# A change to a kernel

A Trainium2 kernel in raw Bass. Each change is traced through the code before it is run; then its result is given, and at the end why.

## The inputs

From the reference program:

~~~python
D_MODEL = 1024
BATCH = 1
SEQ = 256
DEPTH = 1
HEAD_DIM = 64
NSA_HEADS = D_MODEL // 128
NSA_KV_HEADS = 2
NSA_GROUP = NSA_HEADS // NSA_KV_HEADS
CMP_LEN = 32
CMP_STRIDE = 16
CMP_HIDDEN = 4 * HEAD_DIM
SLC_BLOCK = 64
SLC_TOPN = 16
WINDOW = 512
Q_BLOCK = 128
NSA_BRANCHES = 3
POOL_WINDOWS = (2, 4, 8, 16)
POOL_WIDTH = D_MODEL // 4
POOL_GROUP_DIM = POOL_WIDTH // 4
CONV_WIDTH = D_MODEL // 4
CONV_K = 3
N_BRANCHES = 3
NSA_Q_DIM = NSA_HEADS * HEAD_DIM
NSA_KV_DIM = 6 * NSA_KV_HEADS * HEAD_DIM
NSA_GATE_DIM = NSA_HEADS * NSA_BRANCHES
MERGE_GATE_DIM = N_BRANCHES * D_MODEL
IN_SIZES = (NSA_Q_DIM, NSA_KV_DIM, NSA_GATE_DIM, POOL_WIDTH, CONV_WIDTH, CONV_WIDTH, CONV_WIDTH, MERGE_GATE_DIM)
IN_DIM = NSA_Q_DIM + NSA_KV_DIM + NSA_GATE_DIM + POOL_WIDTH + 3 * CONV_WIDTH + MERGE_GATE_DIM
N_EXPERT_GROUPS = 4
EXPERTS_PER_GROUP = 8
N_EXPERTS = N_EXPERT_GROUPS * EXPERTS_PER_GROUP
EXPERT_TOP_K = 2
D_EXPERT = D_MODEL // 4
RMS_EPS = 1e-6
NEG_INF = -1e30
def setup_inputs(seed: int = 0) -> dict:
    key = jax.random.key(seed)
    ks = jax.random.split(key, 24)
    nrm = lambda k, shape, s: jax.random.normal(k, shape, jnp.float32) * s
    L, D = DEPTH, D_MODEL
    return {
        'x': nrm(ks[0], (BATCH, SEQ, D), 1.0),
        'norm1_g': 1.0 + nrm(ks[1], (L, D), 0.02),
        'w_in': nrm(ks[2], (L, D, IN_DIM), D ** -0.5),
        'cmp_pe': nrm(ks[3], (L, 2, CMP_LEN, HEAD_DIM), 0.1),
        'cmp_w1': nrm(ks[4], (L, 2, CMP_LEN * HEAD_DIM, CMP_HIDDEN), (CMP_LEN * HEAD_DIM) ** -0.5),
        'cmp_w2': nrm(ks[5], (L, 2, CMP_HIDDEN, HEAD_DIM), CMP_HIDDEN ** -0.5),
        'w_nsa_proj': nrm(ks[6], (L, NSA_Q_DIM, D), NSA_Q_DIM ** -0.5),
        'pool_w': nrm(ks[7], (L, len(POOL_WINDOWS), POOL_GROUP_DIM, POOL_GROUP_DIM), POOL_GROUP_DIM ** -0.5),
        'pool_scale': 1.0 + nrm(ks[8], (L, POOL_WIDTH), 0.02),
        'w_pool_proj': nrm(ks[9], (L, POOL_WIDTH, D), POOL_WIDTH ** -0.5),
        'conv_w': nrm(ks[10], (L, CONV_K, CONV_WIDTH), CONV_K ** -0.5),
        'w_conv_proj': nrm(ks[11], (L, CONV_WIDTH, D), CONV_WIDTH ** -0.5),
        'w_o': nrm(ks[12], (L, D, D), D ** -0.5),
        'norm2_g': 1.0 + nrm(ks[13], (L, D), 0.02),
        'router_group_w': nrm(ks[14], (L, D, N_EXPERT_GROUPS), D ** -0.5),
        'router_group_b': nrm(ks[15], (L, N_EXPERT_GROUPS), 0.01),
        'router_expert_w': nrm(ks[16], (L, D, N_EXPERTS), D ** -0.5),
        'router_expert_b': nrm(ks[17], (L, N_EXPERTS), 0.01),
        'expert_w1': nrm(ks[18], (L, N_EXPERTS, D, D_EXPERT), D ** -0.5),
        'expert_w3': nrm(ks[19], (L, N_EXPERTS, D, D_EXPERT), D ** -0.5),
        'expert_w2': nrm(ks[20], (L, N_EXPERTS, D_EXPERT, D), D_EXPERT ** -0.5),
        'final_norm_g': 1.0 + nrm(ks[21], (D,), 0.02),
    }
def setup_inputs(seed=0):
    import zlib
    import numpy as np
    out = dict(_drawn_inputs(seed))
    spreads = {}
    factors = {'pool_scale': 4.603,
     'router_group_b': 48.552,
     'router_expert_b': 28.335,
     'final_norm_g': 7.575,
     'cmp_pe': 5.253,
     'norm2_g': 3.387}
    for name, (base, spread) in spreads.items():
        noise = np.random.default_rng([zlib.crc32(name.encode()), seed]).standard_normal(out[name].shape)
        drawn = base * np.exp(spread * noise) if base else spread * noise
        out[name] = __import__('jax').numpy.asarray(drawn.astype(out[name].dtype))
    for name, factor in factors.items():
        out[name] = (out[name] * factor).astype(out[name].dtype)
    return out
~~~

## The kernel

This version passes the check below. Parts that the changes do not touch are left out, as marked.

~~~python
from contextlib import ExitStack
import concourse.bass as bass
from concourse import mybir
ALU = mybir.AluOpType
ACT = mybir.ActivationFunctionType
AX = mybir.AxisListType
F32 = mybir.dt.float32
F32R = mybir.dt.float32r
I32 = mybir.dt.int32
P = 128
D = 1024
T = 256
NT = T // P
KT = D // P
HD = 64
HEADS = 8
KVG = 2
REP = HEADS // KVG
CMP_LEN, CMP_STRIDE = 32, 16
NCMP = T // CMP_STRIDE - CMP_LEN // CMP_STRIDE + 1
POOL_WINDOWS = (2, 4, 8, 16)
PAD = 16
CONV_K = 3
GROUPS, PER_GROUP = 4, 8
NE = GROUPS * PER_GROUP
ROWS = 1 + GROUPS
RC = ROWS * PER_GROUP
HID = D // 4
HT = HID // P
QC = D // 4
NQT = D // QC
CAP = 32
EB = P // CAP
NB = NE // EB
EPS = 1e-6
NEG = -1e30
SLOT = 2048
SLOTS = 24
SINGLES = 6
GATES = HEADS * 3
GELU_C = 0.7978845608028654
(CH_Q, CH_KV, CH_VG, CH_CK, CH_UH, CH_CV, CH_BC, CH_MG) = range(8)
N_G, N_LOOP = 6, 4
CH_NSA = CH_MG + N_G
CH_WO = CH_NSA + 1
N_CHUNKS = CH_WO + 2
VGC = 2 * P + GATES
HALF = D // 2
PROJ = 2 * HALF
SPLITS = [n for n in range(N_CHUNKS) if n not in (CH_CK, CH_CV)]
SLOT_CMP = 0
SLOT_FREE = 4
SLOT_PROJ, SLOT_PROJHI, SLOT_MIX = 7, 8, 9
SET_A, SET_B = 10, 14
SLOT_XLO, SLOT_MERGED, SLOT_O, SLOT_XHI = 18, 19, 20, 21
SLOT_ATT, SLOT_Q = 22, 23
AT = [*range(SLOTS), *range(SLOTS)]
CHUNK_SET = {n: (SET_A, SET_B)[i % 2] for i, n in enumerate(SPLITS)}
NQ1 = KT
NQ2 = NQT
NQ = NQ1 + NQ2
ROUND = 4
NC = ROUND * NQ
ECHUNK = EB * 2 * HID
MAXPASS = T // CAP
HELD = {s: [c for c in range(NC) if AT[c] == s] for s in range(SLOTS)}
def turn(c):
    return HELD[AT[c]].index(c)
def earlier(c):
    return HELD[AT[c]][turn(c) - 1] - (NC if turn(c) == 0 else 0)
PR_G1 = 0
PR_PS = PR_G1 + KT
PR_CW = PR_PS + 2
PR_PE = PR_CW + 2 * CONV_K
PR_G2 = PR_PE + CMP_LEN
PR_N = PR_G2 + KT
K_ID = 0
K_TRI = K_ID + P
K_ONE = K_TRI + P
K_IOTA = K_ONE + P
K_SL = K_IOTA + CAP
K_RK = K_SL + HEADS
K_FOLD = K_RK + PER_GROUP
K_CAP = K_FOLD + 32
K_FOLD2 = K_CAP + MAXPASS
K_CB = K_FOLD2 + RC
K_DIST = K_CB + NT * HEADS * 16
K_CM = K_DIST + 3 * P
K_IC = K_CM + NT * 16
K_N = K_IC + 2 * T
TAKEN = 1024.0
GIVEN = 16
def build(nc, x, params, consts, front, projs, small, wgrp, vecs, routerw, routerb, experts, out):
    with ExitStack() as ctx:
        start = {}
        def sb(name, shape, dt=F32):
            start[name] = (nc.sbuf_base + 31) // 32 * 32
            return ctx.enter_context(nc.sbuf_tensor(name, shape, dt))
        def over(name, shape, base, at=0):
            return nc.alloc_sbuf_tensor_at(name, shape, F32, offset=start[base] + 4 * at)
        def sem(name):
            return ctx.enter_context(nc.semaphore(name))
        bank = [ctx.enter_context(nc.psum_tensor(f"bank{i}", [P, 512], F32)) for i in range(8)]
        h = sb("h", [P, NT, D])
        con = sb("con", [P, K_DIST])
        prm = sb("prm", [P, PR_N])
        ring = sb("ring", [P, SLOTS, SLOT])
        stat = sb("stat", [P, 64])
        part = {s: over(f"part{s}", [P, SLOT], "ring", s * SLOT) for s in range(SET_A, SET_B + 4)}
# ... lines 110 to 147 left out
        PL = PAD + T
# ... lines 149 to 201 left out
        cmask = conf[:, K_CM - K_DIST:K_CM - K_DIST + NT * 16].rearrange("p (t c) -> p t c", c=16)
        icnt = conf[:, K_IC - K_DIST:K_N - K_DIST].rearrange("p (a t) -> p a t", a=2)
        rk8 = con[:, K_RK:K_RK + PER_GROUP]
        fold = con[:, K_FOLD:K_FOLD + 32]
        fold2 = con[:, K_FOLD2:K_FOLD2 + RC]
        steps_of_cap = con[:, K_CAP:K_CAP + MAXPASS]
        x_in = [sem(f"x_in{t}") for t in range(NT)]
        ident_in = sem("ident_in")
        con_in = sem("con_in")
        prm_in = sem("prm_in")
        small_in = sem("small_in")
        vec_in = sem("vec_in")
        first_in = [sem(f"first_in{half}") for half in range(2)]
        chunk_in = {s: sem(f"chunk_in{s}") for s in (0, 1, 2, 3, *range(SET_A, SET_B + 4, 2))}
        proj_in = [sem(f"proj_in{i}") for i in range(2)]
        expert_in = [sem(f"expert_in{i}") for i in range(SLOTS // 2)]
        last_in = sem("last_in")
        single_in = sem("single_in")
        expert_used = sem("expert_used")
        passes_done = sem("passes_done")
        out_done = sem("out_done")
        dve_step = sem("dve_step")
        zeros_set = sem("zeros_set")
        ssq_done = sem("ssq_done")
        rstd_done = sem("rstd_done")
        pool_step = sem("pool_step")
        warm_done = sem("warm_done")
        hi_done = sem("hi_done")
        split_done = sem("split_done")
        scaled = sem("scaled")
        xhi_done = sem("xhi_done")
# ... lines 233 to 329 left out
        def rows(ap):
            return ap.rearrange("p (r e) -> p r e", e=PER_GROUP)
        def of_tile(ap):
            return ap.rearrange("p (t r) -> p t r", t=NT)
        def per_row(ap):
            return ap.unsqueeze(2).to_broadcast([P, NT * ROWS, PER_GROUP])
        def flat(ap):
            n = len(ap.shape) - 1
            names = ["a", "b", "c", "d"][:n]
            return ap.rearrange(f"p {' '.join(names)} -> p ({' '.join(names)})") if n > 1 else ap
        def slot(n, half):
            return (CH_CK, CH_CV).index(n) * 2 + half if n in (CH_CK, CH_CV) else CHUNK_SET[n] + 2 * half
        def raw(n, half):
            return ring[:, slot(n, half)]
        def low(n, half):
            return part[slot(n, half)]
        def high(n, half):
            return part[slot(n, half) + 1]
        def before(n):
            return [m for m in range(n) if slot(m, 0) == slot(n, 0)]
        def splits(n, half):
            return 4 * (half + 1) if n == CH_Q else 8 + 2 * (SPLITS.index(n) - 1) + half + 1
        def q_pair(half, pair):
            return [w[:, 512 * pair:512 * (pair + 1)] for w in (raw(CH_Q, half), high(CH_Q, half), low(CH_Q, half))]
        def floats(n):
            return KT // 2 * VGC if n == CH_VG else SLOT
        def proj(i):
            return ring[:, SLOT_PROJ, (i % 2) * PROJ:(i % 2 + 1) * PROJ]
        def landed(eng, n, half):
            eng.wait_ge(chunk_in[slot(n, half)], 16 * (len(before(n)) + 1))
        def have_high(act, n, half):
            landed(act, n, half)
            c = floats(n)
            nc.scalar.copy(high(n, half)[:, 0:c].bitcast(F32R), raw(n, half)[:, 0:c]).then_inc(hi_done, 1)
        def have_low(dve, n, half):
            c = floats(n)
            dve.wait_ge(hi_done, splits(n, half))
            nc.vector.tensor_tensor(low(n, half)[:, 0:c].bitcast(F32R), raw(n, half)[:, 0:c], high(n, half)[:, 0:c], ALU.subtract).then_inc(split_done, 1)
        def xT(k):
            return bank[(0, 1, 2, 3, 6, 7, 5, 5)[k]][:, (k == 7) * T:((k == 7) + 1) * T]
        def second_out(qt, rows):
            return bank[(0, 3)[qt % 2]][rows, 0:QC]
        def summed(t, qt):
            c = t * QC if qt > 1 else qt * QC
            return bank[4 + t if qt < 2 else 4 + qt][:, c:c + QC]
        block = ctx.enter_context(nc.Block())
        @block.sync
        def _(sp):
# ... lines 378 to 381 left out
                            CH_UH: ((u_full, 1), (h_full, 1)), CH_CV: ((hidp_full, 3), (hidp_full, 4)),
                            CH_BC: ((b_full, 1), (c_full, 1)),
                            CH_NSA: ((y_full, 2 * N_LOOP + NT), (y_full, 2 * N_G))}
            for i in range(N_G):
                last_product[CH_MG + i] = ((g_used, i + 1), (g_full, NT * (i + 1)))
            def front_chunk(n, half):
                if before(n):
                    sp.wait_ge(*last_product[before(n)[-1]][half])
                c = floats(n)
                sp.dma_start(raw(n, half)[:, 0:c], front[n, half, :, 0:c]).then_inc(chunk_in[slot(n, half)], 16)
            def projections(i):
                if i >= 2:
                    sp.wait_ge(y_full, NT * (i - 1))
                sp.dma_start(proj(i), projs[i]).then_inc(proj_in[i % 2], 16)
            def single(c):
                return experts[c // NQ, c % NQ // 2, :, c % 2 * ECHUNK:(c % 2 + 1) * ECHUNK]
            def slots_of(c):
                return ring[:, AT[c]:AT[c] + 2].rearrange("p s c -> p (s c)")
            def early(first, end):
                for c in range(first, end):
                    sp.dma_start(ring[:, c], single(c)).then_inc(expert_in[c // 2], 16)
            sp.dma_start(ident, consts[:, K_ID:K_ID + P]).then_inc(ident_in, 16)
            pieces = front.rearrange("n h p c -> n h (p c)")[CH_Q].rearrange("h (q p c) -> h q p c", q=2, p=P)
            for half in range(2):
                for q, sem_in in ((0, first_in[half]), (1, chunk_in[slot(CH_Q, half)])):
                    sp.dma_start(raw(CH_Q, half)[:, 1024 * q:1024 * (q + 1)], pieces[half, q]).then_inc(sem_in, 16)
            sp.dma_start(con[:, P:], consts[:, P:K_DIST]).then_inc(con_in, 16)
            sp.dma_start(conf[:], consts[:, K_DIST:]).then_inc(con_in, 16)
            front_chunk(CH_KV, 0)
            front_chunk(CH_KV, 1)
            front_chunk(CH_CK, 0)
            front_chunk(CH_CK, 1)
            front_chunk(CH_VG, 0)
            front_chunk(CH_VG, 1)
            front_chunk(CH_CV, 0)
            front_chunk(CH_CV, 1)
# ... lines 418 to 449 left out
            sp.wait_ge(pc_done, 1)
            early(SLOT_Q, SLOTS)
            front_chunk(CH_WO, 0)
            front_chunk(CH_WO, 1)
            sp.wait_ge(oT_done, 2)
            early(SLOT_O, SLOT_XHI)
            front_chunk(CH_WO + 1, 0)
            front_chunk(CH_WO + 1, 1)
            sp.wait_ge(y_full, 2 * N_G)
            early(SLOT_ATT, SLOT_Q)
            sp.wait_ge(wo_used, 1)
            early(SET_A, SET_A + 2)
            sp.wait_ge(tr_full, 2 * NT)
            early(SLOT_MERGED, SLOT_O)
            sp.wait_ge(wo_used, 2)
            early(SET_A + 2, SET_B)
            sp.wait_ge(wo_used, 3)
            early(SET_B, SET_B + 2)
            sp.wait_ge(wo_full, 4)
            early(SET_B + 2, SLOT_MERGED)
            early(SLOT_XHI, SLOT_ATT)
            for c in range(SLOTS, SLOTS + SINGLES):
                sp.wait_ge(expert_used, GIVEN + earlier(c) + 1)
                sp.dma_start(ring[:, AT[c]], single(c)).then_inc(expert_in[AT[c] // 2] if c % 2 else single_in, 16)
            for c in range(SLOTS + SINGLES, NC - 2, 2):
                sp.wait_ge(expert_used, GIVEN + earlier(c + 1) + 1)
                sp.dma_start(slots_of(c), experts[c // NQ, c % NQ // 2]).then_inc(expert_in[AT[c] // 2], 16)
            for c, sem_in in ((NC - 2, expert_in[AT[NC - 2] // 2]), (NC - 1, last_in)):
                sp.wait_ge(expert_used, GIVEN + earlier(c) + 1)
                sp.dma_start(ring[:, AT[c]], single(c)).then_inc(sem_in, 16)
            sp.wait_ge(passes_done, 1)
            passes = sp.value_load(npass[0:1, 0:1], min_val=1, max_val=MAXPASS)
            rounds = experts.rearrange("(r b) q p c -> r b q p c", b=ROUND)
            with sp.Fori(1, passes * (NB // ROUND)) as r:
                for c in range(0, NC - 2, 2):
                    sp.wait_ge(expert_used, r * NC + (GIVEN + earlier(c + 1) + 1))
                    sp.dma_start(slots_of(c), rounds[bass.ds(r % (NB // ROUND), 1), c // NQ, c % NQ // 2]
                                 .rearrange("o p c -> (o p) c")).then_inc(expert_in[AT[c] // 2], 16)
                for c, sem_in in ((NC - 2, expert_in[AT[NC - 2] // 2]), (NC - 1, last_in)):
                    sp.wait_ge(expert_used, r * NC + (GIVEN + earlier(c) + 1))
                    sp.dma_start(ring[:, AT[c]], rounds[bass.ds(r % (NB // ROUND), 1), c // NQ, c % NQ // 2, :, c % 2 * ECHUNK:(c % 2 + 1) * ECHUNK]
                                 .rearrange("o p c -> (o p) c")).then_inc(sem_in, 16)
            sp.wait_ge(expert_used, passes * (NC * NB // ROUND) + (GIVEN - NQ + 2))
            sp.dma_start(fing[:], vecs.to_broadcast([P, D])).then_inc(vec_in, 16)
            for half, t in ((0, 0), (0, 1), (1, 0)):
                c = slice(half * HALF, (half + 1) * HALF)
                sp.wait_ge((dve_fin, act_fin)[t], half + 1)
                sp.dma_start(out[t * P:(t + 1) * P, c], fin[:, t, c]).then_inc(out_done, 16)
            sp.wait_ge(out_done, 16 * 2 * NT)
        @block.gpsimd
        def _(pool):
            nc.gpsimd.memset(upad[:, :, 0:PAD], 0.0).then_inc(zeros_set, 1)
            nc.gpsimd.memset(s2[:, :, 0:PAD], 0.0).then_inc(zeros_set, 1)
            nc.gpsimd.memset(s4[:, :, 0:PAD], 0.0).then_inc(zeros_set, 1)
            nc.gpsimd.memset(zpad[:, :, 0:2], 0.0).then_inc(zeros_set, 1)
            nc.gpsimd.memset(hidT[:], 0.0).then_inc(zeros_set, 1)
# ... lines 506 to 511 left out
            def step(ins):
                steps[0] += 1
                ins.then_inc(pool_step, 1)
                pool.wait_ge(pool_step, steps[0])
            def rstd(col, done):
                nc.gpsimd.tensor_tensor(stat[:, col + 2:col + 4], stat[:, col:col + 2], stat[:, 32:34], ALU.pow).then_inc(done, 1)
            def half_means(first, col, before, done):
                pool.wait_ge(ssq_done, before + NT)
                step(nc.gpsimd.tensor_scalar(stat[:, col:col + 2], stat[:, first:first + 2], EPS, None, ALU.add))
                pool.wait_ge(ssq_done, before + 2 * NT)
                step(nc.gpsimd.tensor_tensor(stat[:, col:col + 2], stat[:, col:col + 2], stat[:, first + 2:first + 4], ALU.add))
                rstd(col, done)
# ... lines 524 to 550 left out
        def _(act):
# ... lines 552 to 561 left out
            def q_high(half, pair):
                if pair < 2:
                    act.wait_ge(first_in[half], 16)
                else:
                    landed(act, CH_Q, half)
                r, hi, lo = q_pair(half, pair)
                nc.scalar.copy(hi.bitcast(F32R), r).then_inc(hi_done, 1)
            def x_high(k):
                act.wait_ge(xT_full, k + 1 if k < 6 else KT)
                nc.scalar.activation(xhi[:, k].bitcast(F32R), xT(k), ACT.Copy,
                                     scale=prm[:, PR_G1 + k:PR_G1 + k + 1]).then_inc(xhi_done, 1)
# ... lines 573 to 616 left out
            def projection_high(i):
                act.wait_ge(proj_in[i % 2], 16 * (i // 2 + 1))
                if i >= 2:
                    act.wait_ge(y_full, NT * (i - 1))
                nc.scalar.copy(projhi[:, i % 2].bitcast(F32R), proj(i)).then_inc(projhi_done, 1)
            projection_high(0)
            def exps(n):
                u = n % 4
                act.wait_ge(s_max, n + 1)
                if n >= 2:
                    act.wait_ge(pT_full, n - 1)
                nc.scalar.activation(sP[:, u % 2, 0:P], sS[:, u % 2, 0:P], ACT.Exp,
                                     bias=smx[:, u % 2, 0:1], accum_out=ssum[:, u, 0:1])
                nc.scalar.activation(sP[:, u % 2, P:3 * P], sS[:, u % 2, P:3 * P], ACT.Exp,
                                     bias=smx[:, u % 2, 1:2], accum_out=ssum[:, u, 1:2]).then_inc(p_done, 1)
            def take_pT(n):
                act.wait_ge(pT_full, n + 1)
                if n >= 2:
                    act.wait_ge(pv_full, n // 2)
                nc.scalar.copy(sPT[n % 2], bank[6][:, 0:3 * P]).then_inc(pT_done, 1)
            def gate_tanh(n, t):
                act.wait_ge(g_full, NT * n + t + 1)
                if n == N_G - 1:
                    act.wait_ge(pv_full, 2 * N_LOOP)
                elif n > 0:
                    act.wait_ge(merge_done, NT * (n - 1) + t + 1)
                else:
                    act.wait_ge(conv_done, 1)
                dst = gates[t + (NT if n == N_G - 1 else 0)]
                nc.scalar.activation(dst, bank[t][:], ACT.Tanh, scale=0.5).then_inc(g_done, 1)
            for i in range(N_LOOP):
# ... lines 648 to 684 left out
            def merged_high(a, t):
                act.wait_ge(tr_full, NT * a + t + 1)
                nc.scalar.copy(mhi[:, 4 * a:4 * a + 4, t * P:(t + 1) * P].bitcast(F32R),
                               bank[(6, 4)[a] + t][:].rearrange("p (k q) -> p k q", q=P)).then_inc(mhi_done, 1)
# ... lines 689 to 695 left out
            def square(n):
                t, half = n % 2, n // 2
                act.wait_ge(h_done, n + 1)
                nc.scalar.activation(bank[n][:], h[:, t, half * 512:(half + 1) * 512], ACT.Square,
                                     scale=D ** -0.5, accum_out=stat[:, 4 + n:5 + n]).then_inc(ssq_done, 1)
            def h2T_part(n):
                act.wait_ge(h2T_full, n + 1)
                nc.scalar.copy(h2T[n], bank[4 + n][:]).then_inc(h2T_done[n // 2], 1)
# ... lines 704 to 715 left out
            def gathered_copy(b):
                act.wait_ge(xg_full, b * 2 + 2)
                for k in range(4):
                    ins = nc.scalar.activation(xgT[:, k], bank[2][:, k * P:(k + 1) * P], ACT.Copy, scale=prm[:, PR_G2 + k:PR_G2 + k + 1])
                ins.then_inc(xg0_done, 1)
            def hidden(after):
                act.wait_ge(hid1_full, after)
                act.wait_ge(cmb_done, after)
                nc.scalar.activation(sl1, bank[0][:, 0:HID], ACT.Silu, scale=rslot).then_inc(silu_done, 1)
                act.wait_ge(hT_full, after)
                nc.scalar.copy(flat(hT), bank[1][:, 0:HT * P]).then_inc(hT_done, 1)
            def second_copy(after, qt):
                act.wait_ge(ye_full, after * NQT + (qt + 1))
                nc.scalar.copy(yN[:, qt * QC:(qt + 1) * QC], second_out(qt, slice(0, P))).then_inc(yn_done, 1)
# ... lines 730 to 741 left out
            def last_square(n, t):
                qt, b = ((1, bank[4 + t][:]), (2, bank[6][:, t * QC:(t + 1) * QC]), (3, bank[7][:, t * QC:(t + 1) * QC]))[n]
                act.wait_ge(comb_done, passes * (NQT * NB) + (qt + 1))
                nc.scalar.activation(last_squares[:, t, (0, 512, 768)[n]:(512, 768, D)[n]], b, ACT.Square,
                                     scale=D ** -0.5, accum_out=stat[:, 12 + NT * n + t:13 + NT * n + t]).then_inc(ssq_done, 1)
# ... lines 747 to 765 left out
        def _(dve):
# ... lines 767 to 769 left out
            def step(ins):
                counted[0] += 1
                ins.then_inc(dve_step, 1)
                dve.wait_ge(dve_step, counted[0])
            def scale_x(t, half):
                dve.wait_ge(rstd_done, t + 1)
                c = slice(half * HALF, (half + 1) * HALF)
                nc.vector.tensor_scalar(xs[:, t, c], h[:, t, c], stat[:, 22 + t:23 + t], None, ALU.mult).then_inc(scaled, 1)
            def q_low(half, pair):
                dve.wait_ge(hi_done, 4 * half + pair + 1)
                r, hi, lo = q_pair(half, pair)
                nc.vector.tensor_tensor(lo.bitcast(F32R), r, hi, ALU.subtract).then_inc(split_done, 1)
            def x_low(k):
                dve.wait_ge(xhi_done, k + 1 if k < 6 else KT)
                nc.vector.scalar_tensor_tensor(xlo[:, k].bitcast(F32R), xT(k), prm[:, PR_G1 + k:PR_G1 + k + 1], xhi[:, k],
                                               ALU.mult, ALU.subtract).then_inc(xnT_done, 1)
# ... lines 786 to 848 left out
            def projection_low(i):
                dve.wait_ge(projhi_done, i + 1)
                nc.vector.tensor_tensor(projlo[:, i % 2].bitcast(F32R), proj(i), projhi[:, i % 2], ALU.subtract).then_inc(proj_split, 1)
            def scores(n):
                i, u = n // 4, n % 4
                g = u % 2
                dve.wait_ge(s_full, n + 1)
                if n >= 2:
                    dve.wait_ge(p_done, n - 1)
                step(nc.vector.scalar_tensor_tensor(sS[:, u % 2], dist, con[:, K_SL + i + g * REP:K_SL + i + g * REP + 1],
                                                    bank[4 + u % 2][:, 0:3 * P], ALU.mult, ALU.add))
                nc.vector.tensor_reduce(smx[:, u % 2, 0:1], sS[:, u % 2, 0:P], AX.X, ALU.max, negate=True)
                nc.vector.tensor_reduce(smx[:, u % 2, 1:2], sS[:, u % 2, P:3 * P], AX.X, ALU.max,
                                        negate=True).then_inc(s_max, 1)
            def weigh(n):
                i, u = n // 4, n % 4
                g, b = u % 2, u // 2
                dve.wait_ge(p_done, n + 1)
                step(nc.vector.reciprocal(coef[:, u], ssum[:, u]))
                gv = gts[:].rearrange("p t (a c) -> p a c t", c=3)[:, i + g * REP, 1 + b]
                step(nc.vector.tensor_tensor(coef[:, u], coef[:, u], gv, ALU.mult))
                nc.vector.tensor_scalar(sP[:, u % 2, 0:P], sP[:, u % 2, 0:P], coef[:, u, 0:1], None, ALU.mult)
                nc.vector.tensor_scalar(sP[:, u % 2, P:3 * P], sP[:, u % 2, P:3 * P], coef[:, u, 1:2], None,
                                        ALU.mult).then_inc(weighed, 1)
            def merge(n, t):
                dve.wait_ge(g_done, NT * n + t + 1)
                dve.wait_ge(y_full, NT * n + t + 1)
                cols = slice(HALF, D) if n in (2, 3, 5) else slice(0, HALF)
                m = merged[:, t, cols]
                gate = gates[t + (NT if n == N_G - 1 else 0)]
                y = bank[(4 if n == N_G - 1 else 2) + t][:]
                if n in (0, 2):
                    nc.vector.scalar_tensor_tensor(m, gate, 1.0, y, ALU.add, ALU.mult).then_inc(merge_done, 1)
                else:
                    step(nc.vector.scalar_tensor_tensor(gate, gate, 1.0, y, ALU.add, ALU.mult))
                    nc.vector.tensor_tensor(m, m, gate, ALU.add).then_inc(merge_done, 1)
            def take_o(i):
                dve.wait_ge(pv_full, 2 * i + 2)
                nc.vector.tensor_copy(oT[:, i], bank[7][:, 0:T]).then_inc(o_read, 1)
# ... lines 888 to 901 left out
            def mixed_pool():
                dve.wait_ge(mix_full, 1)
                for a in range(2):
                    ins = nc.vector.tensor_scalar(poolT[:, a], bank[6][:, a * T:(a + 1) * T],
                                                  prm[:, PR_PS + a:PR_PS + a + 1], 0.5, ALU.mult, ALU.mult)
                ins.then_inc(poolT_done, 1)
            def hidden_read():
                dve.wait_ge(hid_full, 1)
                nc.vector.tensor_copy(hidg[:], bank[7][:, 0:4 * 32].rearrange("p (a c) -> p a c", c=32)[:, :, 0:2 * NCMP]).then_inc(hid_done, 1)
            def gelu_argument():
                dve.wait_ge(hid_done, 1)
                step(nc.vector.tensor_tensor(hidu[:], hidg[:], hidg[:], ALU.mult))
                step(nc.vector.tensor_scalar(hidu[:], hidu[:], 0.044715, 1.0, ALU.mult, ALU.add))
                nc.vector.tensor_tensor(hidu[:], hidu[:], hidg[:], ALU.mult).then_inc(gelu_in, 1)
            def gelu_product():
                dve.wait_ge(tanh_done, 1)
                for g in range(KVG):
                    c = slice(g * NCMP, (g + 1) * NCMP)
                    ins = nc.vector.scalar_tensor_tensor(hidT[:, :, g, 0:NCMP], hidu[:, :, c], 1.0, hidg[:, :, c], ALU.add, ALU.mult)
                ins.then_inc(hidT_done, 1)
# ... lines 922 to 989 left out
            def merged_low(a, t):
                dve.wait_ge(mhi_done, NT * a + t + 1)
                nc.vector.tensor_tensor(mlo[:, 4 * a:4 * a + 4, t * P:(t + 1) * P].bitcast(F32R),
                                        bank[(6, 4)[a] + t][:].rearrange("p (k q) -> p k q", q=P),
                                        mhi[:, 4 * a:4 * a + 4, t * P:(t + 1) * P], ALU.subtract).then_inc(mlo_done, 1)
# ... lines 995 to 1021 left out
            def first_largest(top, gap, key, big, of, vals, inc):
                step(nc.vector.tensor_reduce(top, rows(vals), AX.X, ALU.max))
                ins = nc.vector.tensor_tensor(rows(gap), rows(vals), per_row(top), ALU.subtract)
                if inc:
                    ins.then_inc(sub_done, 1)
                    dve.wait_ge(sub_done, 1)
                else:
                    step(ins)
                step(nc.vector.scalar_tensor_tensor(rows(key), rows(gap), 0.0, rk, ALU.is_equal, ALU.mult))
                step(nc.vector.tensor_reduce(big, rows(key), AX.X, ALU.max))
                step(nc.vector.tensor_tensor(rows(of), rows(key), per_row(big), ALU.is_equal))
# ... lines 1033 to 1049 left out
            def count_passes():
                dve.wait_ge(count_full, 1)
                step(nc.vector.tensor_reduce(pcnt[:, 0:1], bank[0][:, 0:NE], AX.X, ALU.max))
                step(nc.vector.tensor_scalar(pcnt[:, 8:8 + MAXPASS], steps_of_cap, pcnt[:, 0:1], None, ALU.is_lt))
                step(nc.vector.tensor_reduce(pcnt[:, 1:2], pcnt[:, 8:8 + MAXPASS], AX.X, ALU.add))
                step(nc.vector.tensor_scalar(pcnt[:, 2:3], pcnt[:, 1:2], float(NB // ROUND), -1.0, ALU.mult, ALU.add))
                nc.vector.tensor_copy(npass[:], pcnt[:, 1:3]).then_inc(passes_done, 1)
            def select_tokens(of, bb):
                nc.vector.tensor_tensor(sel, iota.unsqueeze(1).unsqueeze(1).to_broadcast([P, NT, EB, CAP]),
                                        of[:, :, bass.ds(bb * EB, EB)].unsqueeze(3).to_broadcast([P, NT, EB, CAP]),
                                        ALU.is_equal).then_inc(sel_step, 1)
            def select_weights(b, bb):
                dve.wait_ge(sel_step, b + 1)
                dve.wait_ge(comb_ready, 1)
                nc.vector.tensor_tensor(selw, sel, comb[:, :, bass.ds(bb * EB, EB)].unsqueeze(3).to_broadcast([P, NT, EB, CAP]),
                                        ALU.mult).then_inc(sel_done, 1)
            def select(b, bb):
                select_tokens(rank, bb)
                select_weights(b, bb)
            def gathered(b):
                dve.wait_ge(xg_full, b * 2 + 2 + 1)
                nc.vector.tensor_tensor(xgT[:, 4:8], bank[2][:].rearrange("p (k s) -> p k s", k=4),
                                        prm[:, PR_G2 + 4:PR_G2 + 8].unsqueeze(2).to_broadcast([P, 4, P]), ALU.mult).then_inc(xg1_done, 1)
                dve.wait_ge(cmb_full, b + 1)
                nc.vector.tensor_copy(rslot, bank[1][:, T:T + 1])
                nc.vector.tensor_copy(cmbT, bank[1][:, 0:T]).then_inc(cmb_done, 1)
            def through(b):
                dve.wait_ge(silu_done, b + 1)
                nc.vector.scalar_tensor_tensor(hN, bank[0][:, HID:2 * HID], rslot, sl1, ALU.mult, ALU.mult).then_inc(hn_done, 1)
# ... lines 1079 to 1100 left out
            def gain(qt, c, sums, squares_done):
                dve.wait_ge(comb_done, passes * (NQT * NB) + (qt + 1))
                dve.wait_ge(ssq_done, squares_done)
                nc.vector.tensor_tensor(fin[:, 1, c], sums, fing[:, c], ALU.mult).then_inc(gained, 1)
# ... lines 1105 to 1118 left out
        def _(pe):
# ... lines 1120 to 1123 left out
            def keep_busy(n, stationary, moving):
                for _ in range(n):
                    mm(bank[7][:, 0:2 * P], stationary, moving, start=True, stop=True)
# ... lines 1127 to 1136 left out
            def product(dst, whi, wlo, ahi, alo, start, stop):
                mm(dst, whi, ahi, start=start, stop=False)
                mm(dst, whi, alo, start=False, stop=False)
                return mm(dst, wlo, ahi, start=False, stop=stop)
            def parts(n, half, c):
                return [w[:, 0:floats(n)].bitcast(F32R).rearrange("p (k c) -> p k c", c=c) for w in (high(n, half), low(n, half))]
            def split(n, half):
                pe.wait_ge(split_done, splits(n, half))
            XH, XL = xhi[:].bitcast(F32R), xlo[:].bitcast(F32R)
            def channels(dst, w, c0, ks=range(KT), last=KT - 1, ahi=XH, alo=XL):
                for k in ks:
                    ins = product(dst, w[0][:, k, c0:c0 + P], w[1][:, k, c0:c0 + P], ahi[:, k], alo[:, k], k == 0, k == last)
                return ins
            def pair(dst, n, half, full):
                split(n, half)
                for a in range(2):
                    ins = channels(dst[:, a * T:(a + 1) * T], parts(n, half, 2 * P), a * P)
                ins.then_inc(full, 1)
# ... lines 1155 to 1177 left out
            def compress(a):
                for half in range(2):
                    landed(pe, (CH_CK, CH_CV)[a], half)
                    w = raw((CH_CK, CH_CV)[a], half).rearrange("p (j c) -> p j c", j=8)
                    for j in range(8):
                        r = slice(32 * (j % 4), 32 * (j % 4) + 32)
                        ins = mm(bank[6 + a][r, 0:2 * P], fpe[:, a, 8 * half + j], w[:, j],
                                 start=(half == 0 and j < 4), stop=(half == 1 and j >= 4))
                    ins.then_inc(hidp_full, 1)
# ... lines 1187 to 1211 left out
            def s_unit(n):
                i, u = n // 4, n % 4
                g, b = u % 2, u // 2
                rows = slice(g * HD, (g + 1) * HD)
                if n >= 2:
                    pe.wait_ge(s_max, n - 1)
                for t in range(NT):
                    ins = mm(bank[4 + u % 2][:, t * P:(t + 1) * P + t * P], qT[rows, i, t * P:(t + 1) * P],
                             kT[rows, b, 0:(t + 1) * P], start=True, stop=True)
                ins.then_inc(s_full, 1)
            def t_unit(n):
                pe.wait_ge(weighed, n + 1)
                if n >= 1:
                    pe.wait_ge(pT_done, n)
                else:
                    pe.wait_ge(poolT_done, 1)
                for c in range(3):
                    ins = nc.tensor.transpose(bank[6][:, c * P:(c + 1) * P], sP[:, n % 2, c * P:(c + 1) * P], ident)
                ins.then_inc(pT_full, 1)
            def pv_units(i, b):
                pe.wait_ge(pT_done, 4 * i + 2 * b + 2)
                if b == 0 and i > 0:
                    pe.wait_ge(o_read, i)
                elif b == 0:
                    pe.wait_ge(hid_done, 1)
                for kt in range(NT):
                    for g in range(KVG):
                        d = slice(g * HD, (g + 1) * HD)
                        q, p = (slice(0, T), slice(0, T)) if kt == 0 else (slice(P, T), slice(2 * P, 3 * P))
                        ins = mm(bank[7][d, q], vN[:, b, kt, d], sPT[g][:, p], start=(b == 0 and kt == 0), stop=(b == 1 and kt == 1))
                ins.then_inc(pv_full, 1)
            def gate(n, half, t):
                split(CH_MG + n, half)
                if half == 0 and n > 0:
                    pe.wait_ge(g_done, NT * (n - 1) + t + 1)
                whi, wlo = parts(CH_MG + n, half, HALF)
# ... lines 1248 to 1253 left out
                if half == 1:
                    ins.then_inc(g_full, 1)
                elif t == NT - 1:
                    ins.then_inc(g_used, 1)
            def mixed_part(n, t):
# ... lines 1259 to 1333 left out
            def nsa(a, t):
# ... lines 1335 to 1340 left out
                OH, OL = ohi.bitcast(F32R), olo.bitcast(F32R)
# ... lines 1342 to 1346 left out
            def merged_turned(a):
                for t in range(NT):
                    pe.wait_ge(merge_done, NT * (N_LOOP + a) + t + 1)
                    for k in range(4):
                        c = (4 * a + k) * P
                        ins = nc.tensor.transpose(bank[(6, 4)[a] + t][:, k * P:(k + 1) * P], merged[:, t, c:c + P], ident)
                    ins.then_inc(tr_full, 1)
            def output(n, k):
                t, half = n % 2, n // 2
                whi, wlo = parts(CH_WO + k // 4, k // 2 % 2, D)
                cols, wc = slice(t * P, (t + 1) * P), slice(half * 512, (half + 1) * 512)
                MH, ML = mhi[:, k].bitcast(F32R), mlo[:, k].bitcast(F32R)
                mm(bank[n][:], MH[:, cols], whi[:, k % 2, wc], start=(k == 0), stop=False)
                mm(bank[n][:], MH[:, cols], wlo[:, k % 2, wc], start=False, stop=False)
                return mm(bank[n][:], ML[:, cols], whi[:, k % 2, wc], start=False, stop=(k == KT - 1))
# ... lines 1362 to 1399 left out
            for qt in (2, 3):
                for t in range(NT):
                    mm(summed(t, qt), ident, h[:, t, qt * QC:(qt + 1) * QC], start=(t == 0), stop=False)
            pe.wait_ge(mask_done, 1)
            mm(bank[1][:, 0:NT * NE], tri, flat(mask), start=True, stop=False)
            mm(bank[1][:, NE:2 * NE], ones, mask[:, 0], start=False, stop=True).then_inc(rank_full, 1)
            for t in range(NT):
                ins = mm(bank[0][:, 0:NE], ones, mask[:, t], start=(t == 0), stop=(t == NT - 1))
            ins.then_inc(count_full, 1)
            def expert(j, q, e):
                return ring[:, AT[j * NQ + q], e * 512:(e + 1) * 512]
            def second_weights(j, qt, ht, e):
                return ring[:, AT[j * NQ + NQ1 + qt], (ht * EB + e) * QC:(ht * EB + e + 1) * QC]
            def have_expert(bb, j, q):
                c = j * NQ + q
                if SLOTS <= c < SLOTS + SINGLES and c % 2 == 0:
                    pe.wait_ge(single_in, 16 * (SINGLES // 2))
                if c == NC - 1:
                    pe.wait_ge(last_in, bb * 16 + 16)
                else:
                    pe.wait_ge(expert_in[AT[c] // 2], bb * (16 * len(HELD[AT[c]])) + 16 * (turn(c) + 2))
            def gather(*ks):
                for k in ks:
                    for t in range(NT):
                        ins = mm(bank[2][:, (k % 4) * P:(k % 4 + 1) * P], h[:, t, k * P:(k + 1) * P],
                                 flat(sel[:, t]), start=(t == 0), stop=(t == NT - 1))
                    if k % 4 == 3:
                        ins.then_inc(xg_full, 1)
            pe.wait_ge(sel_step, 1)
            for k in range(4):
                for t in range(NT):
                    ins = mm(bank[2 + k // 2][:, (k % 2) * P:(k % 2 + 1) * P], h[:, t, k * P:(k + 1) * P],
                             flat(sel[:, t]), start=(t == 0), stop=(t == NT - 1))
                if k % 2:
                    ins.then_inc(xg_full, 1)
            pe.wait_ge(passes_done, 1)
            passes = pe.value_load(npass[0:1, 0:1], min_val=1, max_val=MAXPASS)
            def round_of_blocks(bb, last):
                for j in range(ROUND):
                    b = bb * ROUND + j
                    pe.wait_ge(hn_done, b + 1)
                    for q in range(NQ1):
# ... lines 1442 to 1447 left out
                        if q == 4:
                            pe.wait_ge(xg1_done, b + 2)
                        have_expert(bb, j, q)
                        for e in range(EB):
                            ins = mm(bank[0][CAP * e:CAP * (e + 1)], xgT[:, q, CAP * e:CAP * (e + 1)],
                                     expert(j, q, e), start=(q == 0), stop=(q == NQ1 - 1))
                        if q == NQ1 - 1:
                            ins.then_inc(hid1_full, 1)
                        else:
                            ins.then_inc(expert_used, 1)
                        if q == 2:
                            pe.wait_ge(sel_done, b + 1)
# ... lines 1460 to 1464 left out
                            ins.then_inc(cmb_full, 1)
                        if j == ROUND - 1 and q >= 4:
                            pe.wait_ge(sel_step, b + 2)
                            gather(q - 4)
                    if j < ROUND - 1:
                        pe.wait_ge(sel_step, b + 2)
                        gather(0, 1)
                    pe.wait_ge(hn_done, b + 2)
                    pe.wait_ge(cmb_done, b + 1)
                    pe.sem_inc(expert_used, 1)
                    for k in range(HT):
                        ins = nc.tensor.transpose(bank[1][:, k * P:(k + 1) * P], hN[:, k * P:(k + 1) * P], ident)
                    ins.then_inc(hT_full, 1)
                    if j < ROUND - 1:
                        gather(2)
                    pe.wait_ge(hT_done, b + 2)
                    def second(qt):
                        have_expert(bb, j, NQ1 + qt)
                        for ht in range(HT):
                            for e in range(EB):
                                ins = mm(second_out(qt, slice(CAP * e, CAP * (e + 1))), hT[:, ht, CAP * e:CAP * (e + 1)],
                                         second_weights(j, qt, ht, e), start=(ht == 0), stop=(ht == HT - 1))
                        ins.then_inc(ye_full, 1)
                    def combine(qt):
                        pe.wait_ge(yn_done, b * NQT + (qt + 1) + 1)
                        pe.sem_inc(expert_used, 1)
                        for t in range(NT):
                            ins = mm(summed(t, qt), cmbT[:, t * P:(t + 1) * P], yN[:, qt * QC:(qt + 1) * QC],
                                     start=False, stop=last and j == ROUND - 1 and (qt == 1 or qt > 1 and t == NT - 1))
                        ins.then_inc(comb_done, 1)
                    second(0)
                    if j < ROUND - 1:
                        gather(3)
                    second(1)
                    combine(0)
                    if j < ROUND - 1:
                        second(2)
                        combine(1)
                    else:
                        combine(1)
                        second(2)
                        combine(2)
                    second(3)
                    if j < ROUND - 1:
                        combine(2)
                    combine(3)
            with pe.Fori(0, passes * (NB // ROUND) - 1) as bb:
                round_of_blocks(bb, False)
            round_of_blocks(pe.value_load(npass[0:1, 1:2], min_val=1, max_val=MAXPASS * (NB // ROUND) - 1), True)
def constants():
    import numpy as np
# ... lines 1516 to 1544 left out
def kernel(**inputs):
# ... lines 1546 to 1549 left out
    def tiles(w):
        return w.reshape(-1, P, w.shape[1]).transpose(1, 0, 2).reshape(P, -1)
    w_in = a["w_in"][0]
    o_kv, o_gate = HEADS * HD, HEADS * HD + 6 * KVG * HD
    o_u = o_gate + GATES
    o_m = o_u + 4 * 256
    wq = w_in[:, 0:o_kv].reshape(D, KVG, REP, HD).transpose(0, 2, 1, 3).reshape(D, HEADS * HD)
    front = np.zeros((N_CHUNKS, 2, P, SLOT), np.float32)
    def put(n, w, by_columns=True):
        for half, part in enumerate(np.split(w, 2, axis=1 if by_columns else 0)):
            part = tiles(part)
            front[n, half, :, 0:part.shape[1]] = part
    def gate(i, c0, n):
        return w_in[:, o_m + i * D + c0:o_m + i * D + c0 + n]
    k_cmp, v_cmp, k_slc, v_slc, k_win, v_win = (w_in[:, o_kv + P * i:o_kv + P * (i + 1)] for i in range(6))
    put(CH_Q, wq)
    front[CH_Q] = front[CH_Q].reshape(2, P, 2, SLOT // 2).transpose(0, 2, 1, 3).reshape(2, P, SLOT)
    put(CH_KV, np.concatenate([k_cmp, v_cmp, k_slc, k_win], axis=1))
    put(CH_VG, np.concatenate([v_slc, v_win, w_in[:, o_gate:o_u]], axis=1), False)
# ... lines 1569 to 1574 left out
    projs = np.stack([tiles(a[("w_pool_proj", "w_conv_proj")[i % 2]][0][:, HALF * (i // 2):HALF * (i // 2 + 1)])
                      for i in range(N_LOOP)])
    put(CH_NSA, a["w_nsa_proj"][0].reshape(KVG, REP, HD, D).transpose(1, 0, 2, 3).reshape(HEADS * HD, D))
    for i in range(2):
        put(CH_WO + i, a["w_o"][0][512 * i:512 * i + 512], False)
    params = np.concatenate([
        a["norm1_g"][0].reshape(KT, P), a["pool_scale"][0].reshape(2, P), a["conv_w"][0].reshape(2 * CONV_K, P),
        a["cmp_pe"][0].reshape(CMP_LEN, P), a["norm2_g"][0].reshape(KT, P)]).T
    wgrp = np.zeros((P, 2, P), np.float32)
    for g in range(4):
        o = (g % 2) * HD
        wgrp[o:o + HD, g // 2, o:o + HD] = a["pool_w"][0, g]
    w1 = a["expert_w1"][0].reshape(NB, EB, NQ1, P, HID)
    w3 = a["expert_w3"][0].reshape(NB, EB, NQ1, P, HID)
    w2 = a["expert_w2"][0].reshape(NB, EB, HT, P, NQT, QC)
    experts = np.concatenate([
        np.concatenate([w1, w3], axis=4).transpose(0, 2, 3, 1, 4).reshape(NB, NQ1, P, ECHUNK),
        w2.transpose(0, 4, 3, 2, 1, 5).reshape(NB, NQ2, P, ECHUNK)], axis=1)
    experts = experts.reshape(NB, NQ // 2, 2, P, ECHUNK).transpose(0, 1, 3, 2, 4).reshape(NB, NQ // 2, P, 2 * ECHUNK)
    arrays = {
        "x": a["x"][0],
        "params": params,
        "consts": constants(),
        "front": front,
        "projs": projs,
        "small": tiles(a["cmp_w2"][0].reshape(2 * HID, HD)),
        "wgrp": wgrp.reshape(P, 2 * P),
        "vecs": a["final_norm_g"][None],
        "routerw": tiles(np.concatenate([np.pad(a["router_group_w"][0], ((0, 0), (0, PER_GROUP - GROUPS))), a["router_expert_w"][0],
                                            np.zeros((D, HD - RC), np.float32)], axis=1)),
        "routerb": np.concatenate([a["router_group_b"][0], np.full(PER_GROUP - GROUPS, NEG, np.float32), a["router_expert_b"][0]])[None],
        "experts": experts,
    }
    nc = bacc.Bacc("TRN2", target_bir_lowering=False, num_devices=1, dynamic_dma_scratch_size=256)
    args, feed = [], {}
    for name, v in arrays.items():
        feed[f"in_{name}"] = np.ascontiguousarray(v)
        args.append(nc.dram_tensor(f"in_{name}", v.shape, F32, kind="ExternalInput").ap())
    args.append(nc.dram_tensor("out_y", (T, D), F32, kind="ExternalOutput").ap())
    build(nc, *args)
    r = run(nc, [feed], core_ids=[0])
    return r.results[0]["out_y"].reshape(1, T, D)
~~~

## The check

Each version is built for the chip and then run in the instruction-level simulator with its race detector on. The run must end, and the outputs must be finite and agree with the reference within bounds. A version can fail by a data race, a semaphore race, a deadlock, NaN or inf, wrong values, a read of memory that it has not written, or a refusal by the build. The simulator fills memory that was never written with NaN and refuses most reads of bytes that still belong to an earlier tile.

## Change 1, to the kernel above

~~~diff
--- before.py
+++ after.py
@@ -36,7 +36,8 @@
 NEG = -1e30
 SLOT = 2048
 SLOTS = 24
-SINGLES = 6
+SINGLES = 8
+QUAD = 4
 GATES = HEADS * 3
 GELU_C = 0.7978845608028654
 (CH_Q, CH_KV, CH_VG, CH_CK, CH_UH, CH_CV, CH_BC, CH_MG) = range(8)
@@ -214,7 +215,8 @@
         first_in = [sem(f"first_in{half}") for half in range(2)]
         chunk_in = {s: sem(f"chunk_in{s}") for s in (0, 1, 2, 3, *range(SET_A, SET_B + 4, 2))}
         proj_in = [sem(f"proj_in{i}") for i in range(2)]
-        expert_in = [sem(f"expert_in{i}") for i in range(SLOTS // 2)]
+        expert_in = [sem(f"expert_in{i}") for i in range(SLOTS // QUAD)]
+        last_but_one_in = sem("last_but_one_in")
         last_in = sem("last_in")
         single_in = sem("single_in")
         expert_used = sem("expert_used")
@@ -394,12 +396,12 @@
                     sp.wait_ge(y_full, NT * (i - 1))
                 sp.dma_start(proj(i), projs[i]).then_inc(proj_in[i % 2], 16)
             def single(c):
-                return experts[c // NQ, c % NQ // 2, :, c % 2 * ECHUNK:(c % 2 + 1) * ECHUNK]
-            def slots_of(c):
-                return ring[:, AT[c]:AT[c] + 2].rearrange("p s c -> p (s c)")
+                return experts[c // NQ, c % NQ // QUAD, :, c % QUAD * ECHUNK:(c % QUAD + 1) * ECHUNK]
+            def slots_of(c, n):
+                return ring[:, AT[c]:AT[c] + n].rearrange("p s c -> p (s c)")
             def early(first, end):
                 for c in range(first, end):
-                    sp.dma_start(ring[:, c], single(c)).then_inc(expert_in[c // 2], 16)
+                    sp.dma_start(ring[:, c], single(c)).then_inc(expert_in[c // QUAD], 16)
             sp.dma_start(ident, consts[:, K_ID:K_ID + P]).then_inc(ident_in, 16)
             pieces = front.rearrange("n h p c -> n h (p c)")[CH_Q].rearrange("h (q p c) -> h q p c", q=2, p=P)
             for half in range(2):
@@ -468,26 +470,29 @@
             sp.wait_ge(wo_full, 4)
             early(SET_B + 2, SLOT_MERGED)
             early(SLOT_XHI, SLOT_ATT)
+            LAST = ((NC - 4, 2, expert_in[-1]), (NC - 2, 1, last_but_one_in), (NC - 1, 1, last_in))
             for c in range(SLOTS, SLOTS + SINGLES):
                 sp.wait_ge(expert_used, GIVEN + earlier(c) + 1)
-                sp.dma_start(ring[:, AT[c]], single(c)).then_inc(expert_in[AT[c] // 2] if c % 2 else single_in, 16)
-            for c in range(SLOTS + SINGLES, NC - 2, 2):
-                sp.wait_ge(expert_used, GIVEN + earlier(c + 1) + 1)
-                sp.dma_start(slots_of(c), experts[c // NQ, c % NQ // 2]).then_inc(expert_in[AT[c] // 2], 16)
-            for c, sem_in in ((NC - 2, expert_in[AT[NC - 2] // 2]), (NC - 1, last_in)):
-                sp.wait_ge(expert_used, GIVEN + earlier(c) + 1)
-                sp.dma_start(ring[:, AT[c]], single(c)).then_inc(sem_in, 16)
+                sp.dma_start(ring[:, AT[c]], single(c)).then_inc(expert_in[AT[c] // QUAD] if c % QUAD == QUAD - 1 else single_in, 16)
+            for c in range(SLOTS + SINGLES, NC - QUAD, QUAD):
+                sp.wait_ge(expert_used, GIVEN + earlier(c + QUAD - 1) + 1)
+                sp.dma_start(slots_of(c, QUAD), experts[c // NQ, c % NQ // QUAD]).then_inc(expert_in[AT[c] // QUAD], 16)
+            for c, n, sem_in in LAST:
+                o = c % QUAD * ECHUNK
+                sp.wait_ge(expert_used, GIVEN + earlier(c + n - 1) + 1)
+                sp.dma_start(slots_of(c, n), experts[c // NQ, c % NQ // QUAD, :, o:o + n * ECHUNK]).then_inc(sem_in, 16)
             sp.wait_ge(passes_done, 1)
             passes = sp.value_load(npass[0:1, 0:1], min_val=1, max_val=MAXPASS)
             rounds = experts.rearrange("(r b) q p c -> r b q p c", b=ROUND)
             with sp.Fori(1, passes * (NB // ROUND)) as r:
-                for c in range(0, NC - 2, 2):
-                    sp.wait_ge(expert_used, r * NC + (GIVEN + earlier(c + 1) + 1))
-                    sp.dma_start(slots_of(c), rounds[bass.ds(r % (NB // ROUND), 1), c // NQ, c % NQ // 2]
-                                 .rearrange("o p c -> (o p) c")).then_inc(expert_in[AT[c] // 2], 16)
-                for c, sem_in in ((NC - 2, expert_in[AT[NC - 2] // 2]), (NC - 1, last_in)):
-                    sp.wait_ge(expert_used, r * NC + (GIVEN + earlier(c) + 1))
-                    sp.dma_start(ring[:, AT[c]], rounds[bass.ds(r % (NB // ROUND), 1), c // NQ, c % NQ // 2, :, c % 2 * ECHUNK:(c % 2 + 1) * ECHUNK]
+                for c in range(0, NC - QUAD, QUAD):
+                    sp.wait_ge(expert_used, r * NC + (GIVEN + earlier(c + QUAD - 1) + 1))
+                    sp.dma_start(slots_of(c, QUAD), rounds[bass.ds(r % (NB // ROUND), 1), c // NQ, c % NQ // QUAD]
+                                 .rearrange("o p c -> (o p) c")).then_inc(expert_in[AT[c] // QUAD], 16)
+                for c, n, sem_in in LAST:
+                    o = c % QUAD * ECHUNK
+                    sp.wait_ge(expert_used, r * NC + (GIVEN + earlier(c + n - 1) + 1))
+                    sp.dma_start(slots_of(c, n), rounds[bass.ds(r % (NB // ROUND), 1), c // NQ, c % NQ // QUAD, :, o:o + n * ECHUNK]
                                  .rearrange("o p c -> (o p) c")).then_inc(sem_in, 16)
             sp.wait_ge(expert_used, passes * (NC * NB // ROUND) + (GIVEN - NQ + 2))
             sp.dma_start(fing[:], vecs.to_broadcast([P, D])).then_inc(vec_in, 16)
@@ -1412,12 +1417,14 @@
                 return ring[:, AT[j * NQ + NQ1 + qt], (ht * EB + e) * QC:(ht * EB + e + 1) * QC]
             def have_expert(bb, j, q):
                 c = j * NQ + q
-                if SLOTS <= c < SLOTS + SINGLES and c % 2 == 0:
-                    pe.wait_ge(single_in, 16 * (SINGLES // 2))
+                if SLOTS <= c < SLOTS + SINGLES and c % QUAD == 0:
+                    pe.wait_ge(single_in, 16 * (QUAD - 1) * (SINGLES // QUAD))
                 if c == NC - 1:
                     pe.wait_ge(last_in, bb * 16 + 16)
+                elif c == NC - 2:
+                    pe.wait_ge(last_but_one_in, bb * 16 + 16)
                 else:
-                    pe.wait_ge(expert_in[AT[c] // 2], bb * (16 * len(HELD[AT[c]])) + 16 * (turn(c) + 2))
+                    pe.wait_ge(expert_in[AT[c] // QUAD], bb * 32 + 16 * (QUAD - 1 + turn(c) + 1))
             def gather(*ks):
                 for k in ks:
                     for t in range(NT):
@@ -1590,7 +1597,7 @@
     experts = np.concatenate([
         np.concatenate([w1, w3], axis=4).transpose(0, 2, 3, 1, 4).reshape(NB, NQ1, P, ECHUNK),
         w2.transpose(0, 4, 3, 2, 1, 5).reshape(NB, NQ2, P, ECHUNK)], axis=1)
-    experts = experts.reshape(NB, NQ // 2, 2, P, ECHUNK).transpose(0, 1, 3, 2, 4).reshape(NB, NQ // 2, P, 2 * ECHUNK)
+    experts = experts.reshape(NB, NQ // QUAD, QUAD, P, ECHUNK).transpose(0, 1, 3, 2, 4).reshape(NB, NQ // QUAD, P, QUAD * ECHUNK)
     arrays = {
         "x": a["x"][0],
         "params": params,
~~~

### Trace

1. The diff, hunk by hunk.
- Constants: `SINGLES` goes from 6 to 8, and `QUAD = 4` is new.
- Semaphores: `expert_in` shrinks from 12 to 6, and `last_but_one_in` is new.
- SP helpers: `single`, `slots_of(c, n)` and `early` index by quads.
- SP stream: new `LAST`; singles 24..31, quads 32..40, then `LAST`; the same shape in the `Fori`. Touches `ring`, `experts`, `expert_used`, `single_in`, `last_in`, `expert_in`, `last_but_one_in`.
- PE `have_expert`: new values for `single_in`, `last_but_one_in` and `expert_in`.
- Host: `experts` becomes `(NB, 3, P, 4*ECHUNK)`.

2. Constants by hand. NQ = 8 + 4 = 12, NC = 48, ECHUNK = 4·2·256 = 2048 = SLOT. AT[c] = c mod 24, HELD[s] = [s, s+24], and turn(c) is 0 below 24 and 1 from there. For turn 0, earlier(c) = (c+24) − 48 = c−24; for turn 1 it is also c−24. Since 12, 24 and 48 all divide by 4, no quad straddles an expert block, the end of the ring or a round.

3. Does the host layout match the reads? The reshape `(NB, 3, 4, P, 2048)` with transpose (0,1,3,2,4) puts chunk position c%4 at columns (c%4)·2048 of row p. `single(c)` reads block c//12, quad c%12//4, columns c%4·2048 onward. For c = 30: block 2, quad 1, columns 4096..6144; chunk 30 is q = 6 of block 2, which is quad 1, position 2. For c = 44: block 3, quad 2, o = 0, n = 2, so columns 0..4096 go to slots 20 and 21. For 46, o = 4096 into slot 22; for 47, o = 6144 into slot 23. The contents match.

4. Shapes. `slots_of(32, 4)` is ring[:, 8:12] viewed as [128, 8192], and the source row is 8192 floats. In the loop `rounds` is [2, 4, 3, P, 8192]; indexing with a one-long runtime slice and two integers leaves [1, P, 8192], flattened to [P, 8192]. `LAST` leaves [1, P, n·2048], with n = 1 giving one slot on both sides. Each partition row is one 32 KiB run, and partitions sit in dim 0 as the Trainium skill's DMA page requires. The descriptor count is nowhere near 65,535 per engine. These operands are legal HWDGE copies without a cast.

5. Coverage in round 0: early chunks 0..23 (some of those calls are in left-out lines 418 to 449), singles 24..31, then `range(32, 44, 4)` gives 32, 36, 40, then 44-45, 46, 47. Every chunk from 24 to 47 is loaded once. In the `Fori`, `range(0, 44, 4)` gives eleven quads, followed by the same three.

6. `expert_in` counts. Group g receives four early increments of 16, so 64. The wait for turn 0 with bb = 0 is `16 * (QUAD - 1 + 0 + 1)` = 64. Can 64 arrive before all four have landed? Only if a fifth DMA is counted. The earliest is chunk 27 on group 0: it waits for `expert_used` ≥ 16+3+1 = 20, which PE reaches by consuming chunk 3, after PE has itself seen 64. So 64 means all four landed.

7. Turn 1, bb = 0: the wait is 80. Groups 0 and 1 get their fifth 16 from chunks 27 and 31; groups 2, 3 and 4 from quads 32, 36 and 40; group 5 from 44-45 through `expert_in[-1]`, index 5 = AT[44]//4. All reach 80. In bb = 1, turn 0 adds 16 for 96 and turn 1 gives 112; the formula gives 32+64 = 96 and 32+80 = 112. For general bb the step is 32, so the last trip agrees too.

8. Do singles leave a read uncovered? Chunks 24, 25, 26, 28, 29 and 30 increment `single_in`: 6·16 = 96. The PE wait at c = 24 and c = 28 is 16·3·2 = 96, the full total, so no partial completions can stand in for a missing one. Chunks 25 and 26 come after that wait in PE order, and 27 is covered by `expert_in[0]` ≥ 80.

9. Can the wait for 96 at chunk 24 deadlock, since it also demands chunk 30? Chunk 30 is issued at `expert_used` ≥ 16+6+1 = 23, and chunk 31, behind it, at 24. Per block, PE increments at q = 0..6 (7), once after `hn_done`, and four times in `combine`: 12. Before j = 2, q = 0, PE has made 24 increments, so the count is GIVEN + 24 = 40. The condition is met long before. In later rounds `single_in` stays at 96 and the wait passes. The source of the 16 GIVEN lies in left-out lines, and the diff leaves that constant in force.

10. Do quads starve PE? Quad c waits for GIVEN + c−20, meaning chunk c−21 is used. Reaching chunk c, PE has released all but about two of the earlier chunks, because `combine` lags `second`. The margin is near 20, so SP never waits on something behind its own load.

11. Overwrites. Quad 32 writes slots 8..11 after count 16+12 = 28, when chunks 8..11 are released. The increments for 8..11 sit in `combine`, behind `yn_done`, whose chain comes from `ye_full` on the last matmul of `second`. Loop r = 1, c = 0: 48 + 16 + (−21) + 1 = 44, i.e. 28 chunks, 24..27 being the last held in slots 0..3. c = 20: 48+16+0 = 64, all of round 0 used, so 44..47 are gone from slots 20..23. Each write follows the last read of its whole range.

12. Two in flight on one semaphore? The next DMA for a group is issued only once PE has used all four slots, and PE waited for the group's full count before that. For group 5 the DMA for 20..23 of the next round follows use of 45, 46 and 47, hence the 80 was seen. The DMA page's warning about shared semaphores therefore does not bite.

13. Last two chunks. 46 increments `last_but_one_in` once per round and 47 increments `last_in` once; both waits are bb·16+16: 16, then 32. The next round's issue of 46 needs that round's chunk 22, so chunk 46 of the previous round has been waited for.

14. The tail: `fing` loads after passes·96 + 16 − 12 + 2, two chunks into the last block. Those are chunks 36 and 37; PE waited for their quad, 36..39, before using 36, so no DMA into slots 12..15 is then outstanding. Chunks 44 to 47, in slots 20..23, load at the same places as before. Left-out overlays keep their positions. `sp.wait_ge(passes_done, 1)` still precedes the value load.

15. New names: `last_but_one_in` is created before both blocks, and `LAST` is defined before its two loops in the SP function. The semaphore total falls by five. Left-out parts of `round_of_blocks` (1442 to 1447 and 1460 to 1464) cannot be judged.

16. Weighing: no fault found. The riskiest access is PE reading chunks 24 to 26 and 28 to 30, whose completions are split off; `pe.wait_ge(single_in, 16 * (QUAD - 1) * (SINGLES // QUAD))`, exactly 96, closes it. The forecast is a pass.

Verdict before the run: it passes the check (chance of passing: 93 in 100).

### Result

The version passed the check. It also gave the right result on a Trainium2 chip.

## Why change 1 passed

A near version failed with a semaphore race:

~~~text
SemaphoreRace: PE (I-3204) waits for semaphore $126 single_in >= 48, which can be met by SP (I-190) (incremented it to 16), SP (I-192) (incremented it to 32), SP (I-194) (incremented it to 48) and also by SP (I-198) (incremented it to 64), SP (I-200) (incremented it to 80), SP (I-202) (incremented it to 96): on hardware the wait may pass after either.
~~~

From that version to this one:

~~~diff
--- before.py
+++ after.py
@@ -217,4 +217,5 @@
         proj_in = [sem(f"proj_in{i}") for i in range(2)]
         expert_in = [sem(f"expert_in{i}") for i in range(SLOTS // QUAD)]
+        last_but_one_in = sem("last_but_one_in")
         last_in = sem("last_in")
         single_in = sem("single_in")
@@ -470,5 +471,5 @@
             early(SET_B + 2, SLOT_MERGED)
             early(SLOT_XHI, SLOT_ATT)
-            LAST = ((NC - 4, 2, expert_in[-1]), (NC - 2, 1, expert_in[-1]), (NC - 1, 1, last_in))
+            LAST = ((NC - 4, 2, expert_in[-1]), (NC - 2, 1, last_but_one_in), (NC - 1, 1, last_in))
             for c in range(SLOTS, SLOTS + SINGLES):
                 sp.wait_ge(expert_used, GIVEN + earlier(c) + 1)
@@ -1418,11 +1419,11 @@
                 c = j * NQ + q
                 if SLOTS <= c < SLOTS + SINGLES and c % QUAD == 0:
-                    pe.wait_ge(single_in, 16 * (QUAD - 1) * ((c - SLOTS) // QUAD + 1))
+                    pe.wait_ge(single_in, 16 * (QUAD - 1) * (SINGLES // QUAD))
                 if c == NC - 1:
                     pe.wait_ge(last_in, bb * 16 + 16)
+                elif c == NC - 2:
+                    pe.wait_ge(last_but_one_in, bb * 16 + 16)
                 else:
-                    g = AT[c] // QUAD
-                    loads = 3 if g == SLOTS // QUAD - 1 else 2
-                    pe.wait_ge(expert_in[g], bb * (16 * loads) + 16 * (QUAD - 1 + turn(c) + 1 + (c == NC - 2)))
+                    pe.wait_ge(expert_in[AT[c] // QUAD], bb * 32 + 16 * (QUAD - 1 + turn(c) + 1))
             def gather(*ks):
                 for k in ks:
~~~

The easiest place to break is the eight single loads. Chunks 24, 25, 26, 28, 29 and 30 all increment `single_in`, and SP issues them on `expert_used` thresholds without waiting for one another to land. The near version waited `16 * (QUAD - 1) * ((c - SLOTS) // QUAD + 1)`, which is 48 at c = 24. The message names that wait, PE (I-3204), and says I-198, I-200 and I-202 can meet it as well as I-190, I-192 and I-194.

The deciding rule is on the Trainium skill's DMA page: a DMA's semaphore gains its 16 in parts from engines that finish independently, so with several DMAs in flight an intermediate total does not say which bytes landed. The passing line `16 * (QUAD - 1) * (SINGLES // QUAD)` is 96, all six increments, so no other increment can stand in.

The other differing lines remove the same pattern. The near `LAST` put the loads of 44-45 and of 46 both on `expert_in[-1]`, at thresholds one chunk apart, while PE waited for 80 before chunk 44. The load of 46 could fill that count. No message reports this; not run as a separate fault. `last_but_one_in` leaves one load of that group in flight, so 80 is its full total.

The trace in hindsight. The forecast was right. Step 8 decided it: 6·16 = 96 is the full total of `single_in`. Step 12 is false where it says the next DMA for a group "is issued only once PE has used all four slots". For group 5, the load of 44-45 waits for `GIVEN + earlier(45) + 1`, that is 16 + 22, so only chunks 20 and 21 of slots 20..23 need be used. Its conclusion stands, because PE waits for 64 on that group before it uses chunk 20. Step 13 checks the separate semaphore but does not say that sharing it with 44-45 would race. Step 9 took the 16 of `GIVEN` from left-out lines, and step 5 took part of the early loads from them. The pass settles both doubts for this run.

To carry over. When loads are regrouped over completion semaphores, list for each wait every DMA on that semaphore whose increment is ordered neither after the wait nor after the increments that the wait counts, and check that the awaited value is the full total of them; a part total of these, such as 48 of 96, identifies no load.
